# A change to a kernel

A Trainium2 kernel in Tile. Each change is traced through the code before it is run; then its result is given, and at the end why.

## The inputs

From the reference program:

~~~python
D_MODEL = 1024
BATCH = 1
SEQ = 512
DEPTH = 1
DEC_BATCH = 8
DEC_SEQ = 1
PAST_LEN = 1024
PAGE_SIZE = 128
HEAD_DIM = 64
R_HEADS = 8
R_WIDTH = R_HEADS * HEAD_DIM
DECAY_LORA = 64
ICLR_LORA = 64
GATE_LORA = 128
R_COLS = 3 * R_WIDTH + DECAY_LORA + ICLR_LORA + GATE_LORA
LNX_EPS = 64e-5
CONV_CH = 512
CONV_K = 31
SWA_GROUPS = ((128, 1), (512, 4), (2048, 16))
N_GROUPS = len(SWA_GROUPS)
G_HEADS = 4
A_WIDTH = N_GROUPS * G_HEADS * HEAD_DIM
Q_BLOCK = 128
ATTN_SCALE = HEAD_DIM ** -0.5
N_BRANCH = 3
D_FF = 2816
FFN_K = 3
OFF_R = 0
OFF_C = OFF_R + R_COLS
OFF_Q = OFF_C + 2 * CONV_CH
OFF_K = OFF_Q + A_WIDTH
OFF_V = OFF_K + A_WIDTH
OFF_GATE = OFF_V + A_WIDTH
IN_COLS = OFF_GATE + N_BRANCH * D_MODEL
ALPHA = (2 * DEPTH) ** 0.25
BETA = (8 * DEPTH) ** -0.25
LN_EPS = 1e-5
kernel_name = 'hybrid_rwkv7_conformer_dilated_swa_step'
~~~

The reference program's inputs, by name, type and shape:

~~~text
x_prompt: float32 [1, 512, 1024]
x_sample: float32 [8, 1, 1024]
state_shift: float32 [1, 8, 1, 1792]
state_wkv: float32 [1, 8, 8, 64, 64]
state_conv: float32 [1, 8, 30, 512]
cache_swa_a: float32 [1, 8, 128, 2, 4, 64]
cache_swa_b: float32 [1, 8, 512, 2, 4, 64]
cache_swa_c: float32 [1, 8, 1024, 2, 4, 64]
state_ffn: float32 [1, 8, 2, 5632]
w_in: float32 [1, 1024, 8192]
rwkv_mu: float32 [1, 1792]
rwkv_w0: float32 [1, 512]
rwkv_w_up: float32 [1, 64, 512]
rwkv_a0: float32 [1, 512]
rwkv_a_up: float32 [1, 64, 512]
rwkv_g_up: float32 [1, 128, 512]
rwkv_k_k: float32 [1, 512]
rwkv_k_a: float32 [1, 512]
rwkv_r_k: float32 [1, 8, 64]
rwkv_ln_g: float32 [1, 512]
rwkv_ln_b: float32 [1, 512]
w_rwkv_out: float32 [1, 512, 1024]
conv_dw: float32 [1, 31, 512]
conv_dw_b: float32 [1, 512]
conv_ln_g: float32 [1, 512]
conv_ln_b: float32 [1, 512]
w_conv_out: float32 [1, 512, 1024]
w_attn_out: float32 [1, 256, 1024]
gate_b: float32 [1, 3, 1024]
w_o: float32 [1, 1024, 1024]
ln1_g: float32 [1, 1024]
ln1_b: float32 [1, 1024]
w_ffn_in: float32 [1, 1024, 5632]
ffn_dw: float32 [1, 3, 5632]
ffn_dw_b: float32 [1, 5632]
w_ffn_out: float32 [1, 2816, 1024]
ln2_g: float32 [1, 1024]
ln2_b: float32 [1, 1024]
~~~

## The kernel

This version passes the check below. Parts that the changes do not touch are left out, as marked.

~~~python
import math
from collections import deque
from contextlib import ExitStack
import numpy as np
import concourse.bass as bass
import concourse.tile as tile
from concourse import mybir
F32 = mybir.dt.float32
F32R = mybir.dt.float32r
AF = mybir.ActivationFunctionType
ALU = mybir.AluOpType
AX = mybir.AxisListType
NT = 520
HB = 260
ALPHA = 2.0 ** 0.25
EXPC = math.exp(-0.5)
LN_EPS = 1e-5
GN_EPS = 64e-5
SCALE = 0.125
NEG = -1.0e30
R_ORDER = [12, 13, 4, 5, 6, 7, 0, 1, 2, 3, 8, 9, 10, 11]
G_ORDER = [1, 2, 0]
B_ORDER = [1, 2, 0]
N_EARLY = 0
N_R = 0
Z_ORDER = (R_ORDER[:N_R] + [c for j in range(4) for c in (18 + j, 14 + j)] + R_ORDER[N_R:]
# ... lines 27 to 31 left out
_PP = [('mu', 14), ('w0', 4), ('a0', 4), ('k_k', 4), ('k_a', 4), ('r_k', 4), ('gng', 4), ('gnb', 4),
# ... lines 33 to 38 left out
NPP = _o
# ... lines 40 to 43 left out
    def add(name, a):
        full = np.zeros((128, a.shape[1]), np.float32)
        full[:a.shape[0]] = a
        out.append((name, full))
# ... lines 48 to 62 left out
    row = (p % 32) // 2
# ... lines 64 to 77 left out
    def place(lst):
        off, o = {}, 0
        for n, a in lst:
            off[n] = (o, a.shape[1])
            o += a.shape[1]
        return off, np.concatenate([a for _, a in lst], 1).astype(np.float32)
    return place(plain) + place(out)
COFF, CST, ROFF, CSR = make_consts()
NCST, NCSR = CST.shape[1], CSR.shape[1]
IN_SHAPES = {
    'xT': (128, 8, NT), 'wz': (64, 128, 1024), 'wo': (8, 128, 1024), 'wfi': (44, 128, 1024),
    'wfo': (8, 128, 2816), 'wat': (8, 128, 256), 'wcv': (8, 128, 512), 'wrw': (8, 128, 512), 'lora': (3, 128, 512),
    'pp': (128, NPP), 'cst': (128, NCST), 'csr': (128, NCSR), 'sshift': (128, 14, 8), 'sconv': (128, 4, 8, 30),
# ... lines 91 to 93 left out
OUT_SHAPES = {
# ... lines 95 to 100 left out
def build(tc, nc, I, O):
    V, S, T, G = nc.vector, nc.scalar, nc.tensor, nc.gpsimd
    st = ExitStack()
    HP = 1000000
    NZ, NF, NL, NA = 18, 24, 10, 5
    PD, PA, PG = 3, 2, 3
    LOW = 100000
    AHEAD = (0, 5, 6)
    YG = 7
    GT2 = ()
    LQ = nc.gpsimd
    YK, YI, YL, YA = 20, 50, 8, 4
    def hp(more=0):
        return tc.high_priority(HP + more)
    cp = st.enter_context(tc.tile_pool(name="cp", bufs=1))
    wp = st.enter_context(tc.tile_pool(name="wp", bufs=2))
    pool = st.enter_context(tc.tile_pool(name="pool", bufs=NF))
    ph = ExitStack()
    sp = ph.enter_context(tc.tile_pool(name="sp", bufs=2))
    pd = st.enter_context(tc.tile_pool(name="pd", bufs=PD, space=bass.MemoryType.PSUM))
    pf = st.enter_context(tc.tile_pool(name="pf", bufs=3, space=bass.MemoryType.PSUM))
    dr = st.enter_context(tc.tile_pool(name="dr", bufs=2, space=bass.MemoryType.DRAM))
    def t2(name, shape=(128, NT), dt=F32):
        return pool.tile(list(shape), dt, tag="t2", name=name)
    def z2(name, shape=(128, NT), dt=F32):
        return pool.tile(list(shape), dt, tag="z", bufs=NZ, name=name)
    def l2(name, shape=(128, NT), dt=F32):
        return pool.tile(list(shape), dt, tag="l2", bufs=NL, name=name)
    def a2(name, shape=(128, NT), dt=F32):
        return pool.tile(list(shape), dt, tag="a2", bufs=NA, name=name)
    def fg(name):
        return pf.tile([128, 512], F32, tag="fg", bufs=PG, name=name)
    def fl(name):
        return pf.tile([128, 512], F32, tag="fl", bufs=PA, name=name)
    def act(out, in_, func=AF.Copy, **kw):
        return S.activation(out, in_, func, **kw)
    def tt(out, a, b, op):
        return V.tensor_tensor(out, a, b, op=op)
    def stt(out, a, s, b, op0=ALU.mult, op1=ALU.add):
        return V.scalar_tensor_tensor(out, a, s, b, op0=op0, op1=op1)
    def ts(out, a, s1, s2, op0=ALU.mult, op1=ALU.add):
        return V.tensor_scalar(out, a, s1, s2, op0=op0, op1=op1)
    otz, xiz = t2, t2
    H1, J1, H2, J2 = (1,), range(2,8), (0,1), (7,)
    W = ''
# ... lines 146 to 153 left out
    HS = (slice(0, HB), slice(HB, NT))
    def hact(out, ps, *a, **kw):
        for h in range(2):
            act(out[:, HS[h]], ps[h], *a, **kw)
    def htt(out, ps, b):
        for h in range(2):
            tt(out[:, HS[h]], ps[h], b[:, HS[h]], ALU.mult)
    def hstt(x, a, ps):
        for h in range(2):
            stt(x[:, HS[h]], x[:, HS[h]], a, ps[h])
    x_hi = cp.tile([128, 8, NT], F32R, tag="xh", name="x_hi")
    x_lo = cp.tile([128, 8, NT], F32R, tag="xl", name="x_lo")
    pp = cp.tile([128, NPP], F32, name="pp")
    cst = cp.tile([128, NCST], F32, name="cst")
    csr = cp.tile([128, NCSR], F32R, name="csr")
    def cache_pieces():
        for nm, rows, skip, cut in (('a', 127, 1, 127), ('b', 511, 1, 73), ('c', 1024, 0, 64)):
            for b in range(8):
                for r in range(0, rows, cut):
                    yield (O['o_c' + nm][b:b + 1, r * 512:(r + cut) * 512],
                           I['c' + nm][b:b + 1, (skip + r) * 512:(skip + r + cut) * 512])
    pieces = cache_pieces()
    def cache_step(n=1):
        for _ in range(n):
            pc = next(pieces, None)
            if pc is not None:
                nc.sync.dma_start(*pc)
    nload = [0]
    def split(hi, lo, src):
        act(hi, src)
        return tt(lo, src, hi.bitcast(F32), ALU.subtract)
    def split1(alloc, name, src):
        hi = alloc(f"{name}h", dt=F32R)
        lo = alloc(f"{name}l", dt=F32R)
        split(hi, lo, src)
        return hi, lo
    def parts(key, alloc, name, src):
        return (src,) if key in W else split1(alloc, name, src)
    def wload(src, n):
        raw = wp.tile([128, 8, 128], F32, tag="raw", bufs=2, name="raw")
        with tc.issue_after(x_load.ins):
            ins = nc.sync.dma_start(raw[:, :n].rearrange("p k m -> p (k m)"), src)
        nload[0] += 1
        if nload[0] > 1 and late:
            with tc.issue_after(ins.ins):
                late.popleft()()
        elif nload[0] > 6:
            with tc.issue_after(ins.ins):
                cache_step(2 if nload[0] % 3 == 0 else 1)
        return raw
    def wsplit(raw, n, where=None):
        if where is None:
            where = [[wp.tile([128, 8, 128], F32R, tag=t, name=t) for t in ("whi", "wlo")]]
        ks, k0 = [], 0
        for hi, lo in where:
            m = min(hi.shape[1], n - k0)
            if m > 0:
                split(hi[:, :m], lo[:, :m], raw[:, k0:k0 + m])
                ks += [(hi[:, k], lo[:, k]) for k in range(m)]
            k0 += m
        return ks
    def wunit(src, n, where=None):
        with hp():
            return wsplit(wload(src, n), n, where)
    def wz(*allocs):
        return [[alloc("wz", (128, 4, 128), F32R) for _ in range(2)] for alloc in allocs]
    late = deque()
    w0 = []
    with hp():
        whi0, wlo0 = [wp.tile([128, 8, 128], F32R, tag=t, name=t) for t in ("whi", "wlo")]
        raw0 = wp.tile([128, 8, 128], F32, tag="raw", bufs=2, name="raw")
        nload[0] += 1
        for k in range(8):
            xr = t2(f"xr{k}")
            x_load = nc.sync.dma_start(xr, I['xT'][:, k, :])
            if k < 2:
                q = slice(4 * k, 4 * k + 4)
                nc.sync.dma_start(raw0[:, q].rearrange("p k m -> p (k m)"), I['wz'][0][:, k * 512:k * 512 + 512])
                split(whi0[:, q], wlo0[:, q], raw0[:, q])
            split(x_hi[:, k, :], x_lo[:, k, :], xr)
            w0.append((whi0[:, k], wlo0[:, k]))
    def P(name, i=0, n=1):
        o = PPO[name] + i
        return pp[:, o:o + n]
    def C(name, rows=128):
        o, n = COFF[name]
        return cst[:rows, o:o + n]
    def R(name, rows=128):
        o, n = ROFF[name]
        return csr[:rows, o:o + n]
    ident = C('ident')
    XS = [(x_hi[:, k, :], x_lo[:, k, :]) for k in range(8)]
    sshift = sp.tile([128, 14, 8], F32, name="sshift", bufs=1)
    omu = sp.tile([128, 14], F32, name="omu", bufs=1)
    gbh = sp.tile([128, 24], F32, name="gbh", bufs=1)
    oma = sp.tile([128, 4], F32, name="oma", bufs=1)
    def load_pp():
        nc.sync.dma_start(pp, I['pp'])
        ts(omu, P('mu', 0, 14), -1.0, 1.0)
        V.tensor_scalar(gbh, P('gb', 0, 24), 0.5, None, op0=ALU.mult)
        ts(oma, P('k_a', 0, 4), -1.0, 1.0)
    def load_csr(o, n):
        raw = t2(f"csr{o}")[:, :n]
        nc.sync.dma_start(raw, I['csr'][:, o:o + n])
        act(csr[:, o:o + n], raw)
    lor = []
    def lora_load(l):
        raw = t2(f"lr{l}", (128, 4, 128))
        nc.sync.dma_start(raw.rearrange("p k m -> p (k m)"), I['lora'][l])
        lor.append(parts("l", lambda n, dt: t2(n, (128, 4, 128), dt), f"lw{l}", raw))
    def load_first():
        load_pp()
        nc.sync.dma_start(sshift, I['sshift'])
        if N_R:
            for l in range(3):
                lora_load(l)
    with tc.issue_after(x_load.ins):
        load_first()
    late.extend(lambda o=o: load_csr(o, NCSR // 2) for o in range(0, NCSR, NCSR // 2))
    if not N_R:
        late.extend(lambda l=l: lora_load(l) for l in range(3))
    late.append(lambda: nc.sync.dma_start(cst, I['cst']))
    epsb = cp.tile([128, 2], F32, name="epsb")
    V.memset(epsb[:, 0:1], LN_EPS)
    V.memset(epsb[:, 1:2], GN_EPS)
    last_mm, last_one, nmm, stages = [None], [None], [0], deque()
    def mm3(ps, w, X, first, last, halves):
        for i, h in enumerate(halves):
            for k, ((hi, lo), (xh, xl)) in enumerate(zip(w, X)):
                for q, (a, x) in enumerate(((hi, xh), (hi, xl), (lo, xh))):
                    with ExitStack() as es:
                        if last_mm[0] is not None:
                            es.enter_context(tc.issue_after(last_mm[0].ins))
                        nmm[0] += 1
                        if stages and nmm[0] >= NS:
                            es.enter_context(tc.issue_after(stages.popleft().ins))
                            nmm[0] = 0
                        last_mm[0] = T.matmul(ps[i], lhsT=a, rhs=x[:, HS[h]], start=first and k == 0 and q == 0,
                                              stop=last and k == len(w) - 1 and q == 2)
    def dps(n=2):
        return [pd.tile([128, 512], F32, tag="d", name="ps")[:, :HB] for h in range(n)]
    def densemm(ps, w, X, first=True, last=True, halves=(0, 1)):
        with tc.high_priority(-LOW):
            mm3(ps, w, X, first, last, halves)
    def dense(w, X):
        ps = dps()
        densemm(ps, w, X)
        return ps
    zi = [0]
    def zchunk():
        i = zi[0]
        zi[0] += 1
        w = w0 if i == 0 else wunit(I['wz'][i], 8)
        return dense(w, XS)
    def mmh(name, lhsT, X, psl=None, start=True, stop=True, rows=128):
        r = []
        if len(X) == 1:
            lhsT = lhsT.bitcast(F32)
        for h in range(2):
            p_ = fg(f"{name}{h}") if psl is None else psl[h]
            for i, x in enumerate(X):
                T.matmul(p_[:rows, :HB], lhsT=lhsT, rhs=x[:, HS[h]], start=start and i == 0,
                         stop=stop and i == len(X) - 1)
            r.append(p_)
        return r
    CY = []
    ZM, CU, qkv, mg, ks = {}, [], {}, [], []
    XR, XC, XA, XM = [], [], [], []
    OT = []
    inv = []
    last_m = [None]
    shp = sp.tile([128, 14, 9], F32, name="shp", bufs=1)
    smp = sp.tile([128, 6, 4, 8], F32, name="smp", bufs=1)
    pct = sp.tile([128, 4, 8], F32, name="pct", bufs=1)
    def rchunk(c):
        psv = zchunk()
        ze = z2(f"ze{c}")
        zm = z2(f"zm{c}")
        with hp():
            hact(ze, psv)
            hact(zm, psv, AF.Identity, scale=omu[:, c:c + 1])
        stt(zm[:, 1:512], ze[:, 0:511], P('mu', c), zm[:, 1:512])
        stt(zm[:, 512:520], sshift[:, c, :], P('mu', c), zm[:, 512:520])
        G.tensor_copy(shp[:, c, :], ze[:, 511:520])
        return zm
    def lora(l, p, X, out, *a, **kw):
        for h in range(2):
            ps = fg("lor")[:, :HB]
            wx = ((0, 0), (0, 1), (1, 0))[:2 * len(X) - 1]
            for i, (w, x) in enumerate(wx):
                T.matmul(ps, lhsT=lor[l][w][:, p, :], rhs=X[x][:, HS[h]], start=i == 0, stop=i == len(wx) - 1)
            act(out[:, HS[h]], ps, *a, **kw)
    gs, bdv = [], []
    gt2 = l2
    sqkv = sp.tile([128, 18, 8], F32, name="sqkv", bufs=1)
    stat = [sp.tile([128, 2, 4, 2, 4], F32, name=f"stat{f}", bufs=1) for f in range(2)]
    OF = [[], []]
    def tok(x, i, fam):
        return x[:, i * 128:(i + 1) * 128] if fam == 0 else x[:, i:512:4]
    def res(x, i):
        return x[:, i * 130:i * 130 + 128]
    def hact_res(out, ps):
        for h in range(2):
            act(out.rearrange("p (i n) -> p i n", i=4)[:, :, h * 65:h * 65 + 65],
                ps[h].rearrange("p (n i) -> p i n", i=4))
    def queue(mms):
        prev = None
        for mm in mms:
            with ExitStack() as es:
                if prev is not None:
                    es.enter_context(tc.issue_after(prev.ins))
                prev = mm()
        return prev
    def scores(fam, i):
        ps = [fl("s").rearrange("p (a b) -> p a b", a=2) for a in range(2)]
        lo = 128 if (fam == 0 and i == 0) else 0
        def mm(a, pr, g):
            o = a * 64
            if fam == 0:
                return lambda: T.matmul(ps[a][:, pr, lo:256], lhsT=qkv[0][0][pr][o:o + 64, i * 128:(i + 1) * 128],
                                        rhs=qkv[0][1][pr][o:o + 64, (i - 1) * 128 + lo:(i + 1) * 128],
                                        start=True, stop=True)
            return lambda: T.matmul(ps[a][:, pr, g * 128:(g + 1) * 128], lhsT=res(qkv[1 + g][0][pr], i)[o:o + 64],
                                    rhs=res(qkv[1 + g][1][pr], i)[o:o + 64], start=True, stop=True)
        with hp(), ExitStack() as es:
            if last_po[0] is not None:
                es.enter_context(tc.issue_after(last_po[0].ins))
            queue(mm(a, pr, g) for pr in range(2) for g in ((1, 0) if fam else (0,)) for a in (1, 0))
        mk = C('maskB' if fam else 'maskA')
        out = [a2("sc", (128, 2, 256)) for a in range(2)]
        for pr in range(2):
            for a in range(2):
                s, hd = out[a], 2 * pr + a
                V.tensor_tensor_reduce(s[:, pr, lo:], ps[a][:, pr, lo:], mk[:, lo:], -SCALE, 3.0e38, ALU.add, ALU.min,
                                       stat[fam][:, fam, i, 0, hd:hd + 1])
                act(s[:, pr, lo:], s[:, pr, lo:], AF.Exp, scale=-1.0, bias=stat[fam][:, fam, i, 0, hd:hd + 1],
                    accum_out=stat[fam][:, fam, i, 1, hd:hd + 1])
        return out
    last_po = [None]
    def values(fam, i, s, VT):
        kbs = (1,) if (fam == 0 and i == 0) else (0, 1)
        PTs = []
        for pr in range(2):
            pt = fl("pt").rearrange("p (a b c) -> p a b c", a=2, b=2)
            PT = a2("PT", (128, 2, 2, 128))
# ... lines 399 to 401 left out
            if pr:
                V.tensor_copy(PT[:, :, kbs[0]:], pt[:, :, kbs[0]:])
            else:
                act(PT[:, :, kbs[0]:], pt[:, :, kbs[0]:])
            PTs.append(PT)
        po = fg("po")
        with hp():
            last_po[0] = queue((lambda pr=pr, a=a, kb=kb: T.matmul(
                po[a * 64:a * 64 + 64, pr * 128:pr * 128 + 128], lhsT=VT(kb, 2 * pr + a), rhs=PTs[pr][:, a, kb, :],
                start=kb == kbs[0], stop=kb == 1)) for pr in ((1, 0) if fam else (0, 1)) for kb in kbs for a in range(2))
        for pr in range(2):
            act(tok(OF[fam][pr], i, fam), po[:, pr * 128:pr * 128 + 128])
    def exchange(fam, t):
        a = [stat[0][:, fam, t].rearrange("p q h -> p (q h)"),
             stat[1][32 * t:32 * t + 32, fam].rearrange("p i q h -> p i (q h)")]
        G.dma_start(a[1 - fam], a[fam])
    def family(fam, VT):
        for i in range(4):
            s = scores(fam, i)
            yield YA
            values(fam, i, s, VT(i))
            if fam == 0:
                exchange(0, i)
            yield YA
    def spread(q):
        ex = sp.tile([128, 2, 32, 2], F32, tag="ex", name="ex")
        src = smp[:, q].rearrange("p a b -> p (a b)")
        tt(ex, src[:, None, :, None].to_broadcast([128, 2, 32, 2]),
           C('pm')[:, None, None, :].to_broadcast([128, 2, 32, 2]), ALU.mult)
        ps = fl("spr")
        T.matmul(ps[:, :64], lhsT=ex.rearrange("p a b c -> p (a b c)"), rhs=C('E'), start=True, stop=True)
        return ps
    def stream_rwkv():
# ... lines 435 to 452 left out
        for p in range(4):
            g = t2(f"g{p}")
            lora(2, p, gx, g)
            gd = dr.tile([128, NT], F32, tag=f"gd{p}", bufs=1, name=f"gd{p}")
# ... lines 457 to 459 left out
        for p in range(4):
# ... lines 461 to 465 left out
            ex = act(P1[p][:, :, 1:65], cs[p][:, 0:512].rearrange("p (s j) -> p s j", j=64), AF.Exp, scale=-EXPC)
            with tc.issue_after(ex.ins):
                act(smp[:, 1, p, :], cs[p][:, 512:520], AF.Exp, scale=-EXPC)
            act(cs[p][:, 0:512], cs[p][:, 0:512], AF.Exp, scale=EXPC)
# ... lines 470 to 480 left out
        for p in range(4):
            mmh("n8", R('hz')[:, 96 - 32 * p:194 - 32 * p], sqs[p], psl=n8, start=p == 0, stop=p == 3, rows=98)
        rn = t2("rn", (98, NT))
        for h in range(2):
            act(rn[:, HS[h]], n8[h][:98, :HB], AF.Sqrt)
            V.tensor_scalar(rn[:, HS[h]], rn[:, HS[h]], 1e-12, None, op0=ALU.max)
            V.reciprocal(rn[:, HS[h]], rn[:, HS[h]])
        rn = parts("i", lambda n, dt: t2(n, (98, NT), dt), "rn", rn)
        yield 8
        def seg(x, sb):
            return x[:, sb * 256:sb * 256 + 256].rearrange("p (s j) -> p s j", j=64)
        dX = [[dr.tile([128, 4, 512], F32, tag=f"d{i}{sb}", bufs=1, name=f"d{i}{sb}") for i in range(4)]
              for sb in range(2)]
        vd = dr.tile([128, 4, NT], F32, tag="vd", bufs=1, name="vd")
        scr = dr.tile([2, 2, 2, 16, 1024], F32, tag="scr", bufs=1, name="scr")
        scx = dr.tile([2, 2, 16, 64, 64], F32, tag="scx", bufs=1, name="scx")
        sct = dr.tile([2, 2, 16, 1024], F32, tag="sct", bufs=1, name="sct")
# ... lines 498 to 504 left out
        NB = {}
        for p in range(4):
# ... lines 507 to 509 left out
            for h in range(2):
                stt(kk[:, HS[h]], k[:, HS[h]], P('k_k', p), rb[h][:, :HB], ALU.mult, ALU.mult)
            k1 = t2(f"k1{p}")
            ts(k1, a, P('k_a', p), oma[:, p:p + 1])
# ... lines 514 to 518 left out
            for sb in range(2):
                bk = t2(f"bk{p}{sb}", (128, 4, 2, 64))
                kr = t2(f"kr{p}{sb}", (128, 4, 2, 64))
                cc = slice(sb * 4, sb * 4 + 4)
                pin = seg(cs[p], sb)
                for o in (0, 64):
                    h = slice(o, o + 64)
                    tt(bk[h, :, 1 - o // 64, :], seg(b, sb)[h], pin[h], ALU.mult)
                    tt(bk[h, :, o // 64, :], seg(k1, sb)[h], pin[h], ALU.mult)
# ... lines 528 to 564 left out
            for h in range(2):
                ps = fg("bs")
                q = p * 32
                for i, x in enumerate(rk):
                    T.matmul(ps[:98, :HB], lhsT=R('hz')[:, 96 - q:194 - q].bitcast(x.dtype), rhs=x[:, HS[h]],
                             start=i == 0, stop=i == len(rk) - 1)
                act(bsv[q:q + 2, HS[h]], ps[q:q + 2, :HB])
            yield YK
        bd = dr.tile([128, NT], F32, tag="bd", bufs=1, name="bd")
        G.dma_start(bd, bsv)
        bdv.extend((bd, vd))
        nd = sp.tile([128, 32, 32], F32, tag="nd", bufs=1, name="nd")
        G.dma_start(nd.rearrange("p i j -> p (i j)"), scr.rearrange("a b s c e -> (a b s c) e"))
        xd = sp.tile([128, 32, 32], F32, tag="xd", bufs=1, name="xd")
# ... lines 579 to 601 left out
        XI = {}
        for sb in range(2):
            T1 = t2("T1", (128, 16, 32))
            X = [xiz(f"X{sb}{i}", (128, 4, 2, 64)) for i in range(2)]
# ... lines 606 to 640 left out
        L = {}
        heads = [(p, par) for p in range(4) for par in range(2)]
        def stage(k, n, ins):
            if n >= C0 and k in SG:
                stages.append(ins)
        def reload(n):
            sb, c = n // 4, n % 4
            L[n] = [t2(f"rl{i}", (128, 4, 128)) for i in range(4)]
            for x, d in zip(L[n], dX[sb]):
                LQ.dma_start(x, d[:, :, c * 128:(c + 1) * 128])
            vc = sp.tile([128, 4, 64], F32, tag="vc", name="vc")
            LQ.dma_start(vc, vd[:, :, n * 64:n * 64 + 64])
            L[n].append(vc)
        for sb in range(2):
            for c in range(4):
                first = sb == 0 and c == 0
                n = sb * 4 + c
                A_ = lambda par, p: L[n][par][:, p]
                B_ = lambda p: L[n][2][:, p]
                K_ = lambda p, i: L[n][3][:, p, i * 64:i * 64 + 64]
                X_ = lambda p: XI[sb][p // 2][:, c, p % 2, :]
# ... lines 662 to 677 left out
                for p, par in heads:
                    o, r = par * 64, 64 - par * 64
                    ins = T.matmul(psq[r:r + 64, p * 64:(p + 1) * 64], lhsT=A_(par, p)[o:o + 64, 0:64],
                                   rhs=sv_[o:o + 64, p, par, :], start=p == 0, stop=first and p == 3)
                pso = fg("o")
                if not first:
                    for p, par in heads:
                        o, r = par * 64, 64 - par * 64
# ... lines 686 to 692 left out
                qs = sp.tile([128, 256], F32, tag="qs", name="qs")
# ... lines 694 to 710 left out
                for p, par in heads:
                    o = par * 64
                    ins = T.matmul(pso[o:o + 64, p * 64:p * 64 + 64], lhsT=sv_[:, p, par, :],
                                   rhs=A_(par, p)[:, 64:128], start=first and p == 0, stop=p == 3)
                stage('o', n, ins)
                Sn = sp.tile([128, 4, 64], F32, tag="S", name="S")
                pstv = pst[:, :256].rearrange("p (a b) -> p a b", a=4)
                pcb = pct[:, :, sb * 4 + c, None].to_broadcast([128, 4, 64])
                if first:
                    tt(Sn, pstv, pcb, ALU.mult)
                else:
                    tt(Sn, pstv, Sst, ALU.add)
                    tt(Sn, Sn, pcb, ALU.mult)
# ... lines 724 to 730 left out
    def stream_gn():
# ... lines 732 to 736 left out
        for h in range(2):
            sl = slice(h * 256, 256 + h * 264)
            n = 256 + h * 8
            if h:
                yield ('w', 'o1')
                yield ('w', 'samp')
            def hl(key, name, src, rows=128):
                if key in W:
                    return (src,)
                x = [gt2(f"{name}{i}", (rows, n), F32R) for i in range(2)]
                split(x[0], x[1], src)
                return x
            def mmx(ps, lhsT, x, start=True, stop=True):
                for i, v in enumerate(x):
                    T.matmul(ps, lhsT=lhsT.bitcast(v.dtype), rhs=v, start=start and i == 0,
                             stop=stop and i == len(x) - 1)
            v8 = fl("v8")
            for p in range(4):
# ... lines 755 to 783 left out
    def stream_rsamp():
        yield ('w', 'b1')
        sv = sp.tile([128, 6, 64], F32, name="sv", bufs=1)
        for q in range(5):
            act(sv[:, q, :], spread(q)[:, :64])
        ps = spread(5)
        for vh in range(2):
            act(sv[vh * 64:vh * 64 + 64, 5, 0:32], ps[vh * 64:vh * 64 + 64, vh * 32:vh * 32 + 32])
        so = sp.tile([128, 32], F32, name="so", bufs=1)
        for q in range(4):
# ... lines 794 to 797 left out
            def kb(i):
                return sv[:, i:i + 1, :].to_broadcast([128, 8, 64])
            sa = sp.tile([128, 8], F32, tag="sa", name="sa")
# ... lines 801 to 811 left out
        ps = fl("sot")
# ... lines 813 to 821 left out
    def stream_conv():
        accs = []
        cps = sp.tile([128, 4, 8], F32, name="cps", bufs=1)
# ... lines 825 to 850 left out
        for j in range(4):
            for h in range(2):
                sl = slice(h * HB, (h + 1) * HB)
                stt(accs[j][:, sl], pm[h][:, :HB], -1.0 / 512, accs[j][:, sl])
        pv = [fl(f"cv{h}") for h in range(2)]
        for j in range(4):
            sq = l2(f"csq{j}")
            act(sq, accs[j], AF.Square)
            if j:
                tt(cq, cq, sq, ALU.add)
            else:
                cq = sq
        mmh("cv", R('ones'), parts("b", l2, "cq", cq), psl=pv)
        rs = l2("crs")
        for h in range(2):
            sl = slice(h * HB, (h + 1) * HB)
            act(rs[:, sl], pv[h][:, :HB], AF.Sqrt, bias=epsb[:, 0:1], scale=1.0 / 512)
        V.reciprocal(rs, rs)
        yield 6
# ... lines 870 to 875 left out
    def stream_attn():
# ... lines 877 to 880 left out
        VB = {}
        def vb(i):
            if i not in VB:
                ps = fl("vt")
                for g in range(2):
                    for p in range(2):
                        T.transpose(ps[:, g * 256 + p * 128:g * 256 + p * 128 + 128],
                                    res(qkv[1 + g][2][p], i), ident)
                VB[i] = a2(f"vb{i}", (128, 2, 256))
                act(VB[i], ps.rearrange("p (a b) -> p a b", a=2))
            return lambda kb, hd: VB[i][:, kb, hd * 64:hd * 64 + 64]
# ... lines 892 to 896 left out
        VA = []
# ... lines 898 to 908 left out
        for f in range(2):
            m, l = stat[f][:, :, :, 0], stat[f][:, :, :, 1]
            mx = sp.tile([128, 4, 4], F32, tag="mx", name="mx")
            e = sp.tile([128, 2, 4, 4], F32, tag="me", name="me")
# ... lines 913 to 932 left out
    def stream_asamp():
        yield ('w', 'q0')
        srq = sp.tile([128, 3, 64], F32, name="srq", bufs=1)
        srk = sp.tile([128, 6, 64], F32, name="srk", bufs=1)
        for q in range(9):
            ex = sp.tile([128, 4, 16, 2], F32, tag="ex", name="ex")
# ... lines 939 to 942 left out
            T.matmul(ps[:, :64], lhsT=ex.rearrange("p a b c -> p (a b c)"), rhs=C('E'), start=True, stop=True)
            act(srq[:, q, :] if q < 3 else srk[:, q - 3, :], ps[:, :64])
        scr_ = sp.tile([128, 83], F32, name="scr_", bufs=1)
        for i in range(10):
            yield 2
            kx = l2("kx", (128, 8, 64))
            G.dma_start(kx.rearrange("p a b -> p (a b)"), I['kx'][i])
            g = 0 if i < 4 else (1 if i < 8 else 2)
            tt(kx, kx, srq[:, g:g + 1, :].to_broadcast([128, 8, 64]), ALU.mult)
            V.tensor_reduce(scr_[:, i * 8:i * 8 + 8], kx, axis=AX.X, op=ALU.add)
        tmp3 = sp.tile([128, 3, 64], F32, name="tmp3", bufs=1)
# ... lines 954 to 956 left out
        sml = sp.tile([128, 4], F32, name="sml", bufs=1)
        V.tensor_reduce(sml[:, 0:1], scr_, axis=AX.X, op=ALU.max)
        ps = fl("smx")
        T.transpose(ps[0:1, :128], sml[:, 0:1], ident)
        mxr = sp.tile([1, 2, 128], F32, name="mxr", bufs=1)
# ... lines 962 to 964 left out
        ps = fl("smb")
# ... lines 966 to 968 left out
        ps = fl("sml")
        T.matmul(ps[:, 0:1], lhsT=C('selsum'), rhs=sml[:, 2:3], start=True, stop=True)
        V.reciprocal(sml[:, 3:4], ps[:, 0:1])
        osum = sp.tile([128, 64], F32, name="osum", bufs=1)
        tt(tmp3, srk[:, 3:6, :], scr_[:, 80:83, None].to_broadcast([128, 3, 64]), ALU.mult)
        V.tensor_reduce(osum, tmp3.rearrange("p a b -> p b a"), axis=AX.X, op=ALU.add)
        for i in range(10):
# ... lines 976 to 979 left out
            os2 = sp.tile([128, 64], F32, tag="os2", name="os2")
# ... lines 981 to 983 left out
        ps = fl("sao")
# ... lines 985 to 990 left out
    def stream_dense():
# ... lines 992 to 1012 left out
        def group(g):
            kinds = []
            qkv[g] = kinds
            for t in range(3):
                prs = []
                kinds.append(prs)
                for p in range(2):
# ... lines 1020 to 1022 left out
                    if g == 0:
# ... lines 1024 to 1026 left out
                        if t:
                            G.dma_start(O['o_ka'][t - 1, p], x[:, 384:512])
                    else:
                        with hp():
                            hact_res(x, psv)
# ... lines 1032 to 1038 left out
        def gate(br, j):
            psv = zchunk()
            gt = (t2 if br == B_ORDER[0] and j in GT2 else z2)(f"gt{br}{j}")
            with hp():
                hact(gt, psv, AF.Tanh, scale=0.5, bias=gbh[:, br * 8 + j:br * 8 + j + 1])
            return gt
        outs = {2: ('wat', XA, 2, 'XA'), 1: ('wcv', XC, 4, 'XC'), 0: ('wrw', XR, 4, 'XR')}
        def branch(i, js, na):
# ... lines 1047 to 1053 left out
            for j in js:
                gt = ahead[j] if j < len(ahead) else gate(br, j)
                w = wunit(I[wn][j], n)
                pb = dense(w, X)
                if i == 0:
                    mg.append(gt)
                if i == 2:
                    XM.append((t2(f"m{j}h", dt=F32R), t2(f"m{j}l", dt=F32R)))
                with hp():
                    for h in range(2):
                        stt(gt[:, HS[h]], gt[:, HS[h]], 1.0, pb[h], ALU.add, ALU.mult)
                for sl in HS if i == 2 and j == 7 else (slice(0, NT),):
                    if i:
                        tt(mg[j][:, sl], mg[j][:, sl], gt[:, sl], ALU.add)
                    if i == 2:
                        hi, lo = [x[:, sl] for x in XM[j]]
                        act(hi, mg[j][:, sl], scale=0.5)
                        last_m[0] = stt(lo, mg[j][:, sl], 0.5, hi.bitcast(F32), ALU.mult, ALU.subtract)
                yield 6.5 + 0.8 * n
        yield from group(G_ORDER[0])
# ... lines 1074 to 1079 left out
    def run(streams):
        streams, off = zip(*streams)
        clock = [0.0] * len(streams)
        waits = [None] * len(streams)
        posted = {}
        live = set(range(len(streams)))
        while live:
            ok = [i for i in live if waits[i] is None or waits[i] in posted]
            i = min(ok, key=lambda n: (max(clock[n], posted.get(waits[n], 0.0)), n))
            if waits[i] is not None:
                clock[i] = max(clock[i], posted[waits[i]])
                waits[i] = None
            with ExitStack() as es:
                es.enter_context(tc.high_priority(-off[i][0]))
                if inv and off[i][1]:
                    es.enter_context(tc.issue_after(inv[0].ins))
                r = next(streams[i], None)
            if r is None:
                live.discard(i)
            elif isinstance(r, tuple):
                if r[0] == 'w':
                    waits[i] = r[1]
                else:
                    posted[r[1]] = clock[i]
            else:
                clock[i] += r
    run([(stream_rwkv(), (0, 0)), (stream_gn(), (0, 0)), (stream_attn(), (0, 0)), (stream_asamp(), (10000, 1)), (stream_conv(), (20000, 1)),
         (stream_rsamp(), (0, 1)), (stream_dense(), (0, 0))])
    ph.close()
    rp = st.enter_context(tc.tile_pool(name="rp", bufs=1))
    def proj_ln(units, X, nF, nA, nE, gate, nG, wq, wm, res, lg, lb, out, l2):
        def ones(ps, x, first, last):
            for i, v in enumerate(x):
                ins = T.matmul(ps[:, :HB], lhsT=R('ones'), rhs=v, start=first and i == 0, stop=last and i == 1)
            return ins
        def add(ps, src, whole, first, last, name):
            if whole:
                return T.matmul(ps[:, :HB], lhsT=R('ones').bitcast(F32), rhs=src, start=first, stop=last)
            d = [l2(f"{name}{i}", (128, HB), F32R) for i in range(2)]
            last_dve[0] = split(d[0], d[1], src)
            return ones(ps, d, first, last)
        sums = {}
        def into(key, src, own):
            if key not in sums:
                sums[key] = [src, own]
                return
            x, mine = sums[key]
            if not mine:
                sums[key] = [l2("ls", (128, HB)), True]
            last_dve[0] = tt(sums[key][0], x, src, ALU.add)
        us = {}
        def product(j, halves):
            if j not in us:
                us[j] = units(j)
            ps = dps(len(halves))
            for i, (w, k0) in enumerate(us[j]):
                with ExitStack() as es:
                    if behind:
                        skip[0] -= 1
                        if skip[0] < 0:
                            es.enter_context(tc.issue_after(behind.pop().ins))
                    densemm(ps, w, X[k0:k0 + len(w)], i == 0, i == len(us[j]) - 1, halves)
            return ps
        behind, skip = [], [nG]
        cn, s1, s2 = {}, {}, {}
        def head(h, js, sa, ps):
            for j in js:
                y = res[j][:, HS[h]]
                if ps is None:
                    p_ = product(j, (h,))[0]
                else:
                    p_ = ps[h]
                with hp(4000 - 1000 * h):
# ... lines 1153 to 1157 left out
        def shift(h, sa):
            with hp(3000 - 1000 * h):
                cn[h] = l2("cn", (128, HB))
                act(cn[h], sa[:, :HB], AF.Copy, scale=-1.0 / (128 * nA))
                s1[h], s2[h] = fl(f"ld{h}"), fg(f"lv{h}")
                for j in range(nE, 8):
                    y = res[j][:, HS[h]]
                    stt(y, y, ALPHA, cn[h])
            with hp(2000 - 1000 * h):
                for j in range(nA):
                    y = res[j][:, HS[h]]
                    tt(y, y, cn[h], ALU.add)
                    sq = l2("lsq", (128, HB))
                    act(sq, y, AF.Square)
                    into(("q", h), sq, True)
        def tail(h):
            for j in range(nA, 8):
                p_ = product(j, (h,))[0]
                y = res[j][:, HS[h]]
                with hp(4000 - 1000 * h):
                    if j < nE:
                        stt(y, y, ALPHA, p_)
                        last_dve[0] = tt(y, y, cn[h], ALU.add)
                    else:
                        last_dve[0] = tt(y, y, p_, ALU.add)
                with hp(3500 - 1000 * h):
                    sq = l2("lsq", (128, HB))
                    act(sq, y, AF.Square)
                    if j < 7:
# ... lines 1187 to 1195 left out
        def rstd(h):
            with hp(6000 - 1000 * h):
                m2 = l2("lm2", (128, HB))
                rs[h] = rsd = l2("lrs", (128, HB))
                act(m2, s1[h][:, :HB], AF.Square, scale=1.0 / 1024)
                stt(rsd, s2[h][:, :HB], 1.0 / 1024, m2, ALU.mult, ALU.subtract)
                act(rsd, rsd, AF.Sqrt, bias=epsb[:, 0:1])
                rc[h] = V.reciprocal(rsd, rsd)
                for j in range(nS):
                    y = res[j][:, HS[h]]
                    stt(y, s1[h][:, :HB], -1.0 / 1024, y)
        def finish(h, js, after=None):
            with hp(6000 - 1000 * h):
                for j in js:
                    y = res[j][:, HS[h]]
                    if j >= nS:
                        with tc.issue_after(rc[h].ins):
                            stt(y, s1[h][:, :HB], -1.0 / 1024, y)
                    with ExitStack() as es:
                        if after is not None:
                            es.enter_context(tc.issue_after(after.ins))
                        rc[h] = stt(y, y, P(lg, j), rs[h], ALU.mult, ALU.mult)
                    act(y, y, AF.Identity, bias=P(lb, j))
                    out(j, h, y)
        last_dve = [None]
        if nF:
# ... lines 1222 to 1235 left out
            finish(1, range(8))
        else:
            for h in range(2):
                sa = fl(f"lm{h}")
# ... lines 1240 to 1243 left out
                finish(h, range(8))
    rr = []
    for j in range(8):
        xr = rp.tile([128, NT], F32, name=f"r{j}")
        G.dma_start(xr, I['xT'][:, j, :])
        rr.append(xr)
    h_hi = cp.tile([128, 8, NT], F32R, tag="xh", name="h_hi")
    h_lo = cp.tile([128, 8, NT], F32R, tag="xl", name="h_lo")
    XH = [(h_hi[:, j, :], h_lo[:, j, :]) for j in range(8)]
    def ln1_out(j, h, y):
        split(h_hi[:, j, HS[h]], h_lo[:, j, HS[h]], y)
    def wo_unit(j):
        q = j - nF1
        where = wz(z2, z2) if 2 <= q < 6 else wz(t2, t2) if q == 6 else wz(a2, a2) if q == 7 else None
        with ExitStack() as es:
            if j:
                es.enter_context(tc.issue_after(last_m[0].ins))
            return [(wunit(I['wo'][j], 8, where), 0)]
    proj_ln(wo_unit, XM, nF1, nF1 or 4, nE1, 8, nG1, wq1, wm1, rr, 'l1g', 'l1b', ln1_out, l2)
    sff = rp.tile([128, 44, 8, 2], F32, name="sff")
    nc.sync.dma_start(sff, I['sffn'])
    nc.sync.dma_start(O['o_ffs'], sff)
    sfs = rp.tile([128, 44, 8], F32, name="sfs")
    nu = rp.tile([128, 44, 10], F32, name="nu")
    fw = P('fdw', 0, 132).rearrange("p (c k) -> p c k", k=3)
    stmp = t2("stmp", (128, 44, 8))
    tt(stmp, sff[:, :, :, 0], fw[:, :, 0:1].to_broadcast([128, 44, 8]), ALU.mult)
    tt(sfs, sff[:, :, :, 1], fw[:, :, 1:2].to_broadcast([128, 44, 8]), ALU.mult)
    tt(sfs, sfs, stmp, ALU.add)
    XF = []
    ft = [t2] * NF + [a2] * NA + [l2] * NL + [z2] * (44 - NF - NL - NA)
    FT = [(ft[i], ft[43 - i]) for i in range(22)]
    def ffn_taps(c, u, y):
        G.tensor_copy(nu[:, c, :], u[:, 510:520])
        tt(y[:, 512:520], y[:, 512:520], sfs[:, c, :], ALU.add)
        stt(y[:, 1:512], u[:, 0:511], P('fdw', c * 3 + 1), y[:, 1:512])
        stt(y[:, 2:512], u[:, 0:510], P('fdw', c * 3 + 0), y[:, 2:512])
    def ffn_evac(c, u, y, ps, halves):
        with hp():
            for h, p_ in zip(halves, ps):
                act(u[:, HS[h]], p_)
            for h, p_ in zip(halves, ps):
                act(y[:, HS[h]], p_, AF.Identity, scale=P('fdw', c * 3 + 2), bias=P('fdb', c))
    early = []
    for i in range(NH):
        early.append((wunit(I['wfi'][i], 8, (wz(t2, a2) if i > 3 else wz(z2, z2)) if i >= 2 else None), z2("fu"), z2("fy")))
    for h in range(2):
        for i in range(NH):
            w, u, y = early[i]
            ps = dps(1)
            with ExitStack() as es:
                if h == 0 and i >= NG:
                    es.enter_context(tc.issue_after(last_one[0].ins))
                densemm(ps, w, XH, halves=(h,))
            ffn_evac(i // 2 + 22 * (i % 2), u, y, ps, (h,))
    def ffn_chunk(c, i):
        if i < NH:
            _, u, y = early[i]
        else:
            u, y = z2("fu"), z2("fy")
            ffn_evac(c, u, y, dense(wunit(I['wfi'][i], 8), XH), (0, 1))
        ffn_taps(c, u, y)
        return y
    for i in range(22):
        yg = ffn_chunk(i, 2 * i)
        act(yg, yg, AF.Silu)
        yu = ffn_chunk(22 + i, 2 * i + 1)
        tt(yg, yg, yu, ALU.mult)
        hi, lo = [t(f"f{i}", dt=F32R) for t in FT[i]]
        split(hi, lo, yg)
        XF.append((hi, lo))
    nc.sync.dma_start(O['o_ffn'], nu)
    wb = [cp.tile([128, 4, 8, 128], F32R, tag=t, name=f"w{t}") for t in ("xh", "xl")]
    def fo_units(j):
        r = []
        for i, (k0, n) in enumerate(((0, 8), (8, 8), (16, 6))):
            q = 3 * j + i - 20
            r.append((wunit(I['wfo'][j][:, k0 * 128:(k0 + n) * 128], n,
                            [[wb[0][:, q], wb[1][:, q]]] if q >= 0 else None), k0))
        return r
    def ln2_out(j, h, y):
        nc.sync.dma_start(O['yT'][j][:, HS[h]], y)
    proj_ln(fo_units, XF, 6, 6, 6, gate2, nG2, wq2, wm2, rr, 'l2g', 'l2b', ln2_out, z2)
    st.close()
def pack(inp):
    f = {k: np.asarray(v) for k, v in inp.items()}
    c_ = np.ascontiguousarray
    d = {}
    x = np.concatenate([f['x_prompt'][0], f['x_sample'][:, 0]], 0)
    d['xT'] = c_(x.T.reshape(8, 128, NT).transpose(1, 0, 2))
    def wt(w):
        k, n = w.shape[0] // 128, w.shape[1] // 128
        return w.reshape(k, 128, n, 128).transpose(2, 1, 0, 3)
    d['wz'] = c_(wt(f['w_in'][0])[Z_ORDER].reshape(64, 128, 1024))
    d['wo'] = c_(wt(f['w_o'][0]).reshape(8, 128, 1024))
    order = [c for i in range(22) for c in (i, 22 + i)]
    d['wfi'] = c_(wt(f['w_ffn_in'][0])[order].reshape(44, 128, 1024))
    d['wfo'] = c_(wt(f['w_ffn_out'][0]).reshape(8, 128, 2816))
    d['wat'] = c_(wt(f['w_attn_out'][0]).reshape(8, 128, 256))
    d['wcv'] = c_(wt(f['w_conv_out'][0]).reshape(8, 128, 512))
    d['wrw'] = c_(wt(f['w_rwkv_out'][0]).reshape(8, 128, 512))
    z64 = np.zeros((64, 512), np.float32)
    d['lora'] = c_(np.stack([np.concatenate([f['rwkv_w_up'][0], z64], 0),
                             np.concatenate([z64, f['rwkv_a_up'][0]], 0), f['rwkv_g_up'][0]]))
    def col(v):
        return v.reshape(-1, 128).T
    cols = {
        'mu': col(f['rwkv_mu'][0]), 'w0': col(f['rwkv_w0'][0]), 'a0': col(f['rwkv_a0'][0]),
        'k_k': col(f['rwkv_k_k'][0]), 'k_a': col(f['rwkv_k_a'][0]), 'r_k': col(f['rwkv_r_k'][0].reshape(512)),
        'gng': col(f['rwkv_ln_g'][0]), 'gnb': col(f['rwkv_ln_b'][0]),
        'cdw': f['conv_dw'][0].T.reshape(4, 128, 31).transpose(1, 0, 2).reshape(128, 124),
        'cdb': col(f['conv_dw_b'][0]), 'clg': col(f['conv_ln_g'][0]), 'clb': col(f['conv_ln_b'][0]),
        'gb': col(f['gate_b'][0].reshape(3072)), 'l1g': col(f['ln1_g'][0]), 'l1b': col(f['ln1_b'][0]),
        'fdw': f['ffn_dw'][0].T.reshape(44, 128, 3).transpose(1, 0, 2).reshape(128, 132),
        'fdb': col(f['ffn_dw_b'][0]), 'l2g': col(f['ln2_g'][0]), 'l2b': col(f['ln2_b'][0]),
    }
    d['pp'] = c_(np.concatenate([cols[n] for n, _ in _PP], 1))
    d['cst'] = CST
    d['csr'] = CSR
    d['sshift'] = c_(f['state_shift'][0, :, 0].T.reshape(14, 128, 8).transpose(1, 0, 2))
    d['sconv'] = c_(f['state_conv'][0].transpose(2, 0, 1).reshape(4, 128, 8, 30).transpose(1, 0, 2, 3))
# ... lines 1365 to 1379 left out
def unpack(o):
# ... lines 1381 to 1389 left out
    def heads(a):
        n = a.shape[-1]
        return a.reshape(2, 2, 2, 64, n).transpose(4, 0, 1, 2, 3).reshape(1, 1, n, 2, 4, 64)
# ... lines 1393 to 1395 left out
    sam = [np.concatenate([o['o_c' + n].reshape(8, r, 2, 4, 64), new[i]], 1)[None]
           for i, (n, r) in enumerate((('a', 127), ('b', 511), ('c', 1024)))]
    nu = o['o_ffn'].transpose(2, 1, 0).reshape(10, 5632)
    fp = nu[None, None, 0:2]
# ... lines 1400 to 1403 left out
def kernel(**inputs):
    import concourse.bacc as _bacc
    from concourse.bass_utils import run_bass_kernel_spmd as _run
    packed = pack(inputs)
    nc = _bacc.Bacc("TRN2", target_bir_lowering=False, num_devices=1)
    arrays, ins, outs = {}, {}, {}
    for name, shape in IN_SHAPES.items():
# ... lines 1411 to 1413 left out
        ins[name] = nc.dram_tensor(f"in_{name}_dram", shape, F32, kind="ExternalInput").ap()
    for i, (name, shape) in enumerate(OUT_SHAPES.items()):
        outs[name] = nc.dram_tensor(f"out_{i}_dram", shape, F32, kind="ExternalOutput").ap()
    with tile.TileContext(nc, schedule_with_timeline_sim=True) as tc:
        build(tc, nc, ins, outs)
    r = _run(nc, [arrays], core_ids=[0])
    return unpack({name: r.results[0][f"out_{i}_dram"] for i, name in enumerate(OUT_SHAPES)})
~~~

## The check

Each version is built for the chip and then run in the instruction-level simulator with its race detector on. The run must end, and the outputs must be finite and agree with the reference within bounds. A version can fail by a data race, a semaphore race, a deadlock, NaN or inf, wrong values, a read of memory that it has not written, or a refusal by the build. The simulator fills memory that was never written with NaN and refuses most reads of bytes that still belong to an earlier tile. Tile gives a tile its slot at its first write; tiles of one tag take their slots in the order in which the code first writes them, while other ready work may be reordered; a deadlock over slots is found when the kernel is built.

## Change 1, to the kernel above

~~~diff
--- before.py
+++ after.py
@@ -298,6 +298,34 @@
     def dense(w, X):
         ps = dps()
         densemm(ps, w, X)
+        return ps
+    def dense_form(form, w, X):
+        if isinstance(form, int):
+            bank = [pd.tile([128, 512], F32, tag="d", name="ps") for h in range(2)]
+            ps = [bank[0][:, :HB], bank[1][:, form - HB:form]]
+            out, cut, order = [ps[0], bank[1][:, :form]], [slice(0, HB), slice(2 * HB - form, 2 * HB)], None
+        else:
+            ps = out = dps()
+            cut = HS
+        last = len(w) - 1
+        with tc.high_priority(-LOW):
+            for k, ((hi, lo), (xh, xl)) in enumerate(zip(w, X)):
+                for q, (a, x) in enumerate(((hi, xh), (hi, xl), (lo, xh))):
+                    if form == "rows":
+                        parts_ = [(h, slice(64 * r, 64 * r + 64), slice(0, 128)) for h, r in ((0, 0), (1, 1), (1, 0), (0, 1))]
+                    elif form == "cols":
+                        parts_ = [(h, slice(0, 128), slice(64 * c, 64 * c + 64)) for h in range(2) for c in range(2)]
+                    else:
+                        parts_ = [(h, slice(0, 128), slice(0, 128)) for h in range(2)]
+                    for h, r, c in parts_:
+                        with ExitStack() as es:
+                            if last_mm[0] is not None:
+                                es.enter_context(tc.issue_after(last_mm[0].ins))
+                            nmm[0] += 1
+                            e = form == "rows"
+                            last_mm[0] = T.matmul(out[h][c], lhsT=a[r, c], rhs=x[r, cut[h]],
+                                                  start=k == 0 and q == 0 and (not e or r.start == 64 * h),
+                                                  stop=k == last and q == 2 and (not e or r.start != 64 * h))
         return ps
     zi = [0]
     def zchunk():
@@ -1301,7 +1329,9 @@
             _, u, y = early[i]
         else:
             u, y = z2("fu"), z2("fy")
-            ffn_evac(c, u, y, dense(wunit(I['wfi'][i], 8), XH), (0, 1))
+            form = {8: 512, 9: "rows", 10: 384}.get(i)
+            w = wunit(I['wfi'][i], 8)
+            ffn_evac(c, u, y, dense(w, XH) if form is None else dense_form(form, w, XH), (0, 1))
         ffn_taps(c, u, y)
         return y
     for i in range(22):
~~~

### Trace

1. The hunks, in order.
- Hunk 1 adds `dense_form(form, w, X)`. It takes two PSUM tiles of tag "d" (pool `pd`, `PD` = 3 slots, one bank each), loops k, q, then parts, and issues F32R matmuls chained by `tc.issue_after(last_mm[0].ins)`. Forms: an integer width, "rows", "cols". It increments `nmm` and does not pop `stages`.
- Hunk 2, in `ffn_chunk`, branch `i >= NH`: i = 8 uses form 512, i = 9 "rows", i = 10 form 384; other i keep `dense`. `wunit` moves to its own line.

2. Which chunks are reached? The loop calls `ffn_chunk(i, 2 * i)` and `ffn_chunk(22 + i, 2 * i + 1)`, so the second argument 8 is c = 4, 9 is c = 26, 10 is c = 5. The lines that set `NH` and `NS` are left out; the new forms run only where i >= NH. The early loop keeps two z2 tiles per entry plus eight weight tiles for i = 2, 3 live out of `NZ` = 18: 2·NH + 8 <= 18 gives NH <= 5 if those stay live together, which places 8, 9, 10 in the changed branch. "cols" is not selected.

3. Form 512 (i = 8), by hand. `ps = [bank[0][:, :260], bank[1][:, 252:512]]`. `out = [bank0[:, :260], bank1[:, :512]]`. `cut = [0:260, 8:520]`. Half 1 streams tokens 8..519 into columns 0..511. Column 252 holds token 260, column 511 token 519. `ffn_evac` writes `u[:, 260:520]` from `ps[1]`: 260 columns, tokens 260..519. The mapping is right. The output is 512 fp32 values, exactly one 2 KiB bank, which the Trainium skill ("PSUM — Partial Sum Buffer") gives as the limit of one matmul. `XH` slices have 520 columns, so 8:520 is in bounds and was written by `ln1_out`.

4. Form 384 (i = 10). `ps[1] = bank1[:, 124:384]`, `cut[1] = 136:520`, 384 columns. Column 124 holds token 260, column 383 token 519. Right again. Byte offsets: 136·4 = 544 in SBUF, 124·4 = 496 in PSUM, both multiples of the element size.

5. Flags of the integer forms. `e` is False, so `start` holds at k = 0, q = 0 for each h, and `stop` at k = 7, q = 2. The groups for h = 0 and h = 1 interleave, but each has its own tile and so its own bank; the start of h = 1 clears bits in bank 1 only. Each bank gets 24 full-array matmuls, the first overwriting all 128 partitions of the columns later read. No unwritten column is evacuated.

6. Form "rows" (i = 9), flags. With r0 = rows 0:64 and r1 = rows 64:128, each (k, q) issues: A = (h0, r0), B = (h1, r1), C = (h1, r0), D = (h0, r1).
- k = 0, q = 0: `r.start == 64 * h` gives start on A (0 == 0) and B (64 == 64), none on C, D. Each is the first write to its bank.
- k = 3, q = 1: no flags, four accumulations.
- k = 7, q = 2: `r.start != 64 * h` gives stop on C and D, the last write to each bank.
Each bank receives 48 matmuls; the two row halves add up to the full 128-row contraction. `lhsT=a[r, c]` and `rhs=x[r, cut[h]]` start at the same partition, 0 or 64, as the tile position requires. The sums are right if the writes never overlap in time.

7. Do they overlap? Sequence by bank and row tile: A bank0/r0, B bank1/r1, C bank1/r0, D bank0/r1, then A' bank0/r0.
- A, B: different banks, free to run together.
- B, C: adjacent on TensorE, both write `out[1][0:128]`, all four quadrants, columns 0:260 of one bank, from row tiles 64 and 0.
- C, D: different banks.
- D, A': adjacent, both write bank 0, from row tiles 64 and 0.
The Trainium skill ("TensorE: Matmul & The Clock Gate") states that matmuls start and end in program order, and also that matmuls on distinct row groups run concurrently, starting a few ns apart. Order of start and end therefore does not keep B and C apart. The Trainium skill ("PSUM — Partial Sum Buffer") states that different row tiles may not access one bank at the same time, that software must synchronize them, and that such a pair raised the collision error when measured at four or more fp32 columns. Here there are 260.

8. Does any line put a wait between B and C? The only link is `es.enter_context(tc.issue_after(last_mm[0].ins))`, an edge that fixes queue order and carries no semaphore. Tile gives two TensorE instructions on one bank queue order only; separate tiles per row tile are what would separate them, and B and C share the tile `out[1]`. The printed code elsewhere keeps row tiles apart: `scores` allocates `ps[a]` per row offset `o = a * 64`, and the `psq` loop sends alternate row tiles to different quadrants `r = 64 - par * 64`. In "rows" neither device is present. The conflict stands at k = 0, q = 0 (B, C) and repeats on every trip: 24 B–C pairs and 23 D–A' pairs.

9. Slots of tag "d". Each form takes two of three slots, as `dense` does. New: both tiles are first written at the start. `mm3` wrote the second only after 24 matmuls on the first. B needs a second slot, held by half 1 or half 0 of the previous chunk. Those are released by `ffn_evac` of that chunk, whose activations depend on earlier matmuls and on z2 slots for `u`, `y`, freed by earlier chunks' taps and splits. None of these waits on the new matmuls, so no cycle forms; TensorE only stalls.

10. Moved `wunit` and the dropped pop. `u, y = z2("fu"), z2("fy")` still precede it, and slots are given at first write, so the order of weight loads and splits is the same. The missing `stages.popleft()` removes at most an issue-order edge to an RWKV matmul that finished before `ph.close()`; it guards no data. The unused name `order` has no effect. No SBUF or PSUM space is added.

11. Weighing. Form 512 runs first and checks out on indices, flags and bank size. Form 384 does too. The builder's treatment of 64-row F32R operands is not printed, and the Trainium skill does not say that they are refused; a refusal at build, or Tile adding its own wait, remain the lesser possibilities. The fault shown by the printed lines is present on every schedule: at i = 9, consecutive matmuls from row tiles 64 and 0 write the same PSUM bank and quadrants with queue order alone between them. The forecast is a PSUM bank conflict reported as a data race, first at the pair B, C of k = 0, q = 0.

Verdict before the run: it fails with a data race (chance of passing: 17 in 100).

### Result

The version failed with a data race.

~~~text
PsumBankConflict: PSUM bank conflict (core 0): PE WRITE(ps_9183) and the earlier PE WRITE(ps_9183) both use PSUM bank 1, partitions 0-31, and nothing orders them: the earlier instruction is PE instruction #5466 and engine PE is only synchronized with PE instructions through #5464. PSUM collision: two Tensor Engine matmuls from different row tiles (stationary operands at SBUF partitions 64 and 0, tiling mode 64x128) write the same PSUM bank quadrant (partitions 0-127 and 0-127) without ordering. The PE array runs different row tiles of one tiling mode concurrently; on trn2 this is NRT error 1004 (PSUM_COLLISION) at 4 or more fp32 columns per matmul and silently wrong sums at 1-2 columns.
Prior Instruction I-9185 :  PE Matmult wait:S[Activation_49]>=705 out=[dt.float32@ps_9183_set:[[512, 128], [1, 260]]] in=[dt.float32r@h_hi_7806_set+266500:[[4160, 64], [1, 260]], dt.float32r@whi_9178_set+65536:[[1024, 64], [1, 128]]] start_tensor_calc=True stop_tensor_calc=False tile_size=(64, 128) tile_position=(64, 0) 
Current Instruction I-9186 :  PE Matmult out=[dt.float32@ps_9183_set:[[512, 128], [1, 260]]] in=[dt.float32r@h_hi_7806_set+260:[[4160, 64], [1, 260]], dt.float32r@whi_9178_set:[[1024, 64], [1, 128]]] start_tensor_calc=False stop_tensor_calc=False tile_size=(64, 128) tile_position=(0, 0) 
~~~

## Trying a fix

Steps 7 and 8 found it: I-9185 is B (`tile_position=(64, 0)`), I-9186 is C (`(0, 0)`), both writing `ps_9183` in bank 1 over 260 columns. Each row tile needs its own PSUM tile; the third "d" slot cannot supply two more, "fg" can, and evacuation must add the partial sums.

~~~diff
--- before.py
+++ after.py
@@ -306,6 +306,8 @@
             out, cut, order = [ps[0], bank[1][:, :form]], [slice(0, HB), slice(2 * HB - form, 2 * HB)], None
         else:
-            ps = out = dps()
-            cut = HS
+            ps = dps()
+            if form == "rows":
+                ps += [fg("rows")[:, :HB] for h in range(2)]
+            out, cut = ps, HS
         last = len(w) - 1
         with tc.high_priority(-LOW):
@@ -323,8 +325,6 @@
                                 es.enter_context(tc.issue_after(last_mm[0].ins))
                             nmm[0] += 1
-                            e = form == "rows"
-                            last_mm[0] = T.matmul(out[h][c], lhsT=a[r, c], rhs=x[r, cut[h]],
-                                                  start=k == 0 and q == 0 and (not e or r.start == 64 * h),
-                                                  stop=k == last and q == 2 and (not e or r.start != 64 * h))
+                            last_mm[0] = T.matmul(out[h + 2 * (r.start // 64)][c], lhsT=a[r, c], rhs=x[r, cut[h]],
+                                                  start=k == 0 and q == 0, stop=k == last and q == 2)
         return ps
     zi = [0]
@@ -1311,6 +1311,9 @@
             for h, p_ in zip(halves, ps):
                 act(u[:, HS[h]], p_)
+            for h, p_ in zip(halves, ps[2:]):
+                tt(u[:, HS[h]], u[:, HS[h]], p_, ALU.add)
             for h, p_ in zip(halves, ps):
-                act(y[:, HS[h]], p_, AF.Identity, scale=P('fdw', c * 3 + 2), bias=P('fdb', c))
+                act(y[:, HS[h]], u[:, HS[h]] if len(ps) > 2 else p_, AF.Identity,
+                    scale=P('fdw', c * 3 + 2), bias=P('fdb', c))
     early = []
     for i in range(NH):
~~~

Each of four banks now receives 24 matmuls from one row tile, with one start and one stop. The form holds two "d" and two of three "fg" slots; the first normalization's "fg" use precedes it and the second's follows, so no cycle is expected. Each vector add reads one PSUM input. The new risks are the changed rounding, and a fault at i = 10 that the race hid; both look small. Chance of passing: 88 in 100.

The patched version passed the check.

The run confirms that the patched version has no reported conflict and gives values within bounds; it was not run on a chip. The patch cures the fault: each row tile has its own PSUM tiles, and the issue order of the four parts is kept. It gives up summing both row tiles in one bank and takes two "fg" slots. That earlier "fg" use precedes it rests partly on left-out lines.

## Why change 1 failed

The deciding rule is in the Trainium skill ("PSUM — Partial Sum Buffer"): different row tiles may not write one bank quadrant together, and software must order them. Before the change, `mm3` used all 128 rows, so a dense unit had no second row tile. A chip would be harmed too: the same page reports error 1004 at 4 or more fp32 columns.

The trace in hindsight. Steps 7 and 8 decided it and hold. The counts hold too: 48 matmuls per bank, 24 and 23 pairs, offsets 544 and 496.

Step 2 bounded the left-out `NH` only on the condition that the counted `z2` tiles stay live together. The failing run shows that i = 9 reached the new branch, and so i = 10 does as well; whether i = 8 does still rests on `NH`. The patched version passed with form 384 in place, which bears out step 4. Step 10's "finished before `ph.close()`" rests on no printed wait.

The failing run settles both doubts of step 11: the build accepted 64-row F32R operands, and Tile added no wait. It also agrees with step 9, since the build found no slot cycle.

To carry over. When matmuls use different row tiles, list the stationary operand's start partition and the output's bank and quadrants for each matmul in issue order. Where two row tiles of one tiling mode write the same bank quadrant, move one output to another bank or quadrant, or order the two writes with a wait or an explicit drain, because queue order on TensorE does not keep them apart. Under Tile, a PSUM tile per row tile gives separate banks.
